# A change to a kernel

A Trainium2 kernel in raw Bass. Each change is traced through the code before it is run; then its result is given, and at the end why.

## The inputs

From the reference program:

~~~python
D_MODEL = 1024
BATCH = 1
SEQ = 512
DEPTH = 2
GRID_W = 64
CTX_LEN = 256
HEAD_DIM = 64
A_HEADS = 4
A_VDIM = 2 * HEAD_DIM
B_HEADS = 8
B_KV_HEADS = 2
C_HEADS = D_MODEL // HEAD_DIM
NA_WIN_H = 8
NA_WIN_W = 16
RPB_H = 2 * NA_WIN_H - 1
RPB_W = 2 * NA_WIN_W - 1
N_GROUPS = 4
EXPERTS_PER_GROUP = 8
N_EXPERTS = N_GROUPS * EXPERTS_PER_GROUP
TOP_K_INNER = 2
D_EXPERT = 512
MOE_BLOCK = 128
Q_BLOCK = 128
ROPE_THETA = 10000.0
N_EVEN = (DEPTH + 1) // 2
N_ODD = DEPTH // 2
DN_ALPHA = (2.0 * DEPTH) ** 0.25
DN_BETA = (8.0 * DEPTH) ** -0.25
A_QK = A_HEADS * 2 * HEAD_DIM
A_V = A_HEADS * A_VDIM
B_Q = B_HEADS * HEAD_DIM
B_KV = B_KV_HEADS * HEAD_DIM
EVEN_IN = 2 * A_QK + A_V + B_Q + 2 * B_KV
EVEN_OUT = A_V + B_Q
C_WIDTH = C_HEADS * HEAD_DIM
ODD_IN = 3 * C_WIDTH
kernel_name = "hybrid_diffattn_gqa_natten_hmoe_deepnorm"
_drawn_inputs = setup_inputs
def setup_inputs(seed: int = 0) -> dict:
    key = jax.random.key(seed)
    ks = jax.random.split(key, 21)
    D = D_MODEL
    def nrm(k, shape, scale):
        return jax.random.normal(k, shape, jnp.float32) * scale
    return {
        "x": nrm(ks[0], (BATCH, SEQ, D), 1.0),
        "c": nrm(ks[1], (BATCH, D), 1.0),
        "ctx": nrm(ks[2], (BATCH, CTX_LEN, D), 1.0),
        "c_ctx": nrm(ks[3], (D,), 1.0),
        "w_mod": nrm(ks[4], (DEPTH, D, 6 * D), 0.5 * D ** -0.5),
        "b_mod": nrm(ks[5], (DEPTH, 6 * D), 0.01),
        "ln_g": 1.0 + nrm(ks[6], (DEPTH, 2, D), 0.02),
        "ln_b": nrm(ks[7], (DEPTH, 2, D), 0.01),
        "w_in_even": nrm(ks[8], (N_EVEN, D, EVEN_IN), D ** -0.5),
        "w_out_even": nrm(ks[9], (N_EVEN, EVEN_OUT, D), DN_BETA * EVEN_OUT ** -0.5),
        "diff_lam": nrm(ks[10], (N_EVEN, 4, HEAD_DIM), 0.1),
        "diff_subln_g": 1.0 + nrm(ks[11], (N_EVEN, A_VDIM), 0.02),
        "gqa_qk_g": 1.0 + nrm(ks[12], (N_EVEN, 2, HEAD_DIM), 0.02),
        "w_in_odd": nrm(ks[13], (N_ODD, D, ODD_IN), D ** -0.5),
        "w_out_odd": nrm(ks[14], (N_ODD, C_WIDTH, D), DN_BETA * C_WIDTH ** -0.5),
        "na_rpb": nrm(ks[15], (N_ODD, C_HEADS, RPB_H, RPB_W), 0.02),
        "router_g": nrm(ks[16], (DEPTH, D, N_GROUPS), D ** -0.5),
        "router_e": nrm(ks[17], (DEPTH, D, N_EXPERTS), D ** -0.5),
        "w1": nrm(ks[18], (DEPTH, N_EXPERTS, D, D_EXPERT), D ** -0.5),
        "w3": nrm(ks[19], (DEPTH, N_EXPERTS, D, D_EXPERT), D ** -0.5),
        "w2": nrm(ks[20], (DEPTH, N_EXPERTS, D_EXPERT, D), DN_BETA * D_EXPERT ** -0.5),
    }
def setup_inputs(seed=0):
    import zlib
    import numpy as np
    out = dict(_drawn_inputs(seed))
    spreads = {}
    factors = {'ctx': 3.481,
     'b_mod': 8.0,
     'ln_b': 2.699,
     'diff_lam': 8.0,
     'diff_subln_g': 115.51,
     'gqa_qk_g': 38.775,
     'na_rpb': 200.0}
    for name, (base, spread) in spreads.items():
        noise = np.random.default_rng([zlib.crc32(name.encode()), seed]).standard_normal(out[name].shape)
        drawn = base * np.exp(spread * noise) if base else spread * noise
        out[name] = jnp.asarray(drawn.astype(out[name].dtype))
    for name, factor in factors.items():
        out[name] = (out[name] * factor).astype(out[name].dtype)
    return out
~~~

## The kernel

This version passes the check below. Parts that the changes do not touch are left out, as marked.

~~~python
import math
from contextlib import ExitStack
import concourse.bass as bass
from concourse import mybir
P = 128
D = 1024
KT = D // P
SEQ, CTX = 512, 256
NTOK = CTX + SEQ
NT = NTOK // P
NCT = CTX // P
DEPTH = 2
MOE_TOK = [NTOK, SEQ]
GRID_W, ROWS_N, WIN_W = 64, SEQ // 64, 16
RPB_H, RPB_W = 15, 31
HD = 64
NE, NG, EPG = 32, 4, 8
DE = 512
EVEN_IN, ODD_IN = 2304, 3072
ALPHA = (2.0 * DEPTH) ** 0.25
LAM_INIT = 0.8 - 0.6 * math.exp(0.0)
# ... lines 22 to 28 stand in the diff
C_ID, C_TRI, C_ONE, C_IOTA, C_PRIO, C_PRIO4, C_TOK, C_MASK = 0, 128, 256, 384, 416, 448, 452, 458
C_W = 458 + 34
SLOT = 12288
Q0, K0, V0, BK0, BV0, P0, PT0, RS0, RT0, RO0 = 0, 1536, 2304, 3072, 3840, 4608, 7680, 9216, 9728, 10240
WC0 = SLOT
WO0 = SLOT
TA0 = SLOT + 8192
H2T0, TMP0 = TA0, TA0 + 2048
class Steps:
    def __init__(self, eng, sem):
        self.eng, self.sem, self.base, self.n = eng, sem, 0, 0
    def did(self, ins):
        ins.then_inc(self.sem, 1)
        self.n += 1
    def settle(self):
        self.eng.wait_ge(self.sem, self.base + self.n)
    def then(self, ins):
        self.did(ins)
        self.settle()
# ... lines 48 to 53 left out
def build(nc, A, out):
    f32, i32 = mybir.dt.float32, mybir.dt.int32
    ALU, ACT, AX = mybir.AluOpType, mybir.ActivationFunctionType, mybir.AxisListType
    ds = bass.ds
    ctx = ExitStack()
# ... lines 59 to 66 left out
    SKEW = LR + 7 * RPB_W + 15 + 32
    skew_d = dram("rpb_skewed", [P * SKEW + 64])
    with ctx:
        def sb(name, shape, dt=f32):
            return ctx.enter_context(nc.sbuf_tensor(name, shape, dt))
        sems = {}
        def S(name):
            if name not in sems:
                sems[name] = ctx.enter_context(nc.semaphore(name))
            return sems[name]
        X = sb("X", [P, NT, D])
        HT = sb("HT", [P, KT, NTOK])
        OO = sb("OO", [P, NT, D])
        ROWS = sb("ROWS", [P, 8, D])
        BIG = sb("BIG", [P, 2 * SLOT])
        CO = sb("CO", [P, C_W])
# ... lines 83 to 87 left out
        SUBG = sb("SUBG", [P, P])
        LAM = sb("LAM", [P, 4])
# ... lines 90 to 102 stand in the diff
        IDX = sb("IDX", [P, NB], i32)
        IDT = sb("IDT", [P, NB], i32)
        PB = ctx.enter_context(nc.psum_tensor("PB", [P, 8, 512], f32))
        PF = PB[:, :, :].rearrange("p b n -> p (b n)")
        HF = HT[:, :, :].rearrange("p k n -> p (k n)")
        OF = OO[:, :, :].rearrange("p k n -> p (k n)")
        ident = CO[:, C_ID:C_ID + P]
# ... lines 110 to 119 left out
        LMV = OF[:, 544:800].rearrange("p (a n) -> p a n", a=4)
        LMT = OF[:, 800:928].rearrange("p (a n) -> p a n", a=2)
# ... lines 122 to 133 stand in the diff
        WO = [BIG[:, WO0 + 4096 * n:WO0 + 4096 * (n + 1)].rearrange("p (k n) -> p k n", k=KT) for n in range(2)]
        TAB = BIG[:, TA0:TA0 + 2304].rearrange("p (a t s n) -> p a t s n", a=3, t=NT, s=2)
        RAW = BIG[:, 9216:9216 + 2 * 256].rearrange("p (s n) -> p s n", s=2)
# ... lines 137 to 143 stand in the diff
        XG = [HF[:, 1024 * u:1024 * (u + 1)] for u in range(2)]
        XT = [HF[:, 2048 + 768 * u:2048 + 768 * (u + 1)].rearrange("p (k n) -> p k n", k=KT) for u in range(2)]
# ... lines 146 to 148 left out
        YG = [OF[:, 2048 * (u + 1):2048 * (u + 2)].rearrange("p (k n) -> p k n", k=2) for u in range(2)]
        def grid(n, w=NE):
# ... lines 151 to 159 stand in the diff
        def wait(eng, what, l, n):
            eng.wait_ge(S(what), n + l * LAYER0.get(what, 0) + CREDIT.get(what, 0))
# ... lines 162 to 164 left out
        def overflow(eng, l, body):
            wait(eng, "routed", l, 1)
# ... lines 167 to 176 left out
        PIECES = [(NCT, slice(0, 64), 0), (NCT, slice(64, P), GRID_W - 8)] + [
            (NCT + j, slice(0, P), 16 * j - 8) for j in range(1, 4)]
        def cols(rows, col, part):
            n = (part.stop - part.start) // ROWS_N
            return rows.rearrange("(r c) d -> c r d", c=GRID_W)[col:col + n, :, :]
# ... lines 182 to 184 left out
        MOE_TILES = tiles_of
        PER_MAP = ("scores", "max", "exp")
        UNIT_STEPS = PER_MAP + ("probs_T", "pt_a", "pt_d", "o", "o_out")
        class Phase:
            def __init__(self, name, iters, units, maps, local):
# ... lines 190 to 195 stand in the diff
            def wait(self, eng, what, n):
                eng.wait_ge(self.s(what), n + (self.before[what] if what in UNIT_STEPS else 0))
            def after(self, other):
                for w in UNIT_STEPS:
                    self.before[w] = other.before[w] + other.iters * other.nu * (other.maps if w in PER_MAP else 1)
                return self
            def nk(self, t):
                return CTX if (t < NCT) else NTOK
            def jt(self, t):
                if self.local:
                    return ([2, 5, 0, 1] if t == NCT else [t - 1, t, 0, 1]), 4
                return ([0, 1], 1) if t < NCT else ([0, 1, 2, 3, 4, 5], 4)
            def region(self, u, m):
                if self.local:
                    return u % 4
# ... lines 211 to 216 stand in the diff
        def _(sp):
            for l in range(DEPTH):
                wm = A["w_mod"][l].rearrange("(k p) n -> p k n", p=P)
                for i_ in ([None] if l else [0, None]):
                    if i_ == 0:
                        for u in range(3):
                            sp.dma_start(WM[u], wm[:, :, 512 * u:512 * (u + 1)]).then_inc(S(f"wmod_loaded{u}"), 16)
                        continue
                    lo = 0 if l else 1
                    with sp.Fori(lo, 4) as i:
                        for u in range(3):
                            sp.wait_ge(S("wmod_used"), 12 * l + i * 3 + (u - 2))
                            sp.dma_start(WM[u], wm[:, :, ds(i * 1536 + 512 * u, 512)]).then_inc(S(f"wmod_loaded{u}"), 16)
            def head_weights(ph, src, parts, cols):
                with sp.Fori(0, ph.iters // 2) as i2:
                    for b in range(2):
                        i = i2 * 2 + b
                        ph.wait(sp, "w_free", i + 1)
                        for dst, width, start, step in parts:
# ... lines 236 to 242 stand in the diff
                w1 = A["w1"][l].rearrange("e (k p) f -> e p k f", p=P)
                w3 = A["w3"][l].rearrange("e (k p) f -> e p k f", p=P)
                w2 = A["w2"][l].rearrange("e (k p) f -> e p k f", p=P)
                def load(e, u, up, down):
                    sp.dma_start(W1[u], w1[e]).then_inc(up, 16)
                    sp.dma_start(W3[u], w3[e]).then_inc(up, 16)
# ... lines 249 to 257 left out
                def block_weights(b, q):
                    ex = sp.value_load(OVI[0:1, l, ds(b, 1)], min_val=0, max_val=NE - 1)
                    sp.wait_ge(S("over_free"), q + 1 + l)
                    sp.dma_start(W1[0], w1[ds(ex, 1)].rearrange("e p k f -> (e p) k f")).then_inc(S("over_loaded"), 16)
                    sp.dma_start(W3[0], w3[ds(ex, 1)].rearrange("e p k f -> (e p) k f")).then_inc(S("over_loaded"), 16)
                    sp.dma_start(W2[0], w2[ds(ex, 1)].rearrange("e p k f -> (e p) k f")).then_inc(S("over_loaded"), 16)
                overflow(sp, l, block_weights)
            we = A["w_in_even"][0].rearrange("(k p) n -> p k n", p=P)
            wd = A["w_in_odd"][0].rearrange("(k p) n -> p k n", p=P)
# ... lines 267 to 273 stand in the diff
            w_out(1, A["w_out_odd"][0].rearrange("(k p) n -> p k n", p=P))
            experts(1)
            for n, t in enumerate(tiles_of[1]):
                wait(sp, "x_new", 1, n + 1)
                for t_, half, col in PIECES:
                    if t_ == t:
                        sp.dma_start(cols(out[0], col, half), X[half, t, :]).then_inc(S("stored"), 16)
            sp.wait_ge(S("stored"), 16 * len(PIECES))
        @block.tensor
        def _(pe):
            mm = nc.tensor.matmul
            tr = nc.tensor.transpose
# ... lines 286 to 317 left out
            def project_rows(ph, i, w, width, trs):
                def mms(t):
                    if t >= 2:
                        ph.wait(pe, "pj_out", 6 * i + t - 1)
                    for k in range(KT):
                        last = mm(PB[:, 6 + t % 2, 0:width], HT[:, k, P * t:P * (t + 1)], w[:, k, 0:width],
                                  start=k == 0, stop=k == KT - 1)
                    last.then_inc(ph.s("pj"), 1)
                def trans(t):
                    ph.wait(pe, "rope", 6 * i + t + 1)
# ... lines 328 to 341 stand in the diff
                        ph.wait(pe, "exp", (ph.nu * i + u) * 2)
                    if ph.local and u >= 4:
                        ph.wait(pe, "max", ph.nu * i + u - 3)
                    if ph.maps == 1 and not ph.local and u >= 2:
# ... lines 346 to 352 stand in the diff
                            mm(PB[:, r, P:2 * P], qt, kt[:, CTX + P * b:CTX + P * (b + 1)], start=True, stop=True)
                            last = mm(PB[:, r, 256:512], qt, kt[:, 0:CTX], start=True, stop=True)
# ... lines 355 to 398 left out
            def w_free(ph):
                for _ in range(2):
                    pe.nop(nofuse=True).then_inc(ph.s("w_free"), 1)
            def loop(ph, body):
                with pe.Fori(0, ph.iters // 2) as i2:
                    for b in range(2):
                        body(i2 * 2 + b, i2, b)
            def rows_iter(ph, width, trs, nw, kt, v):
                def body(i, i2, b):
                    ph.wait(pe, f"w_loaded{b}", (i2 + 1) * 16 * nw)
                    project_rows(ph, i, WC[b], width, trs)
                    ph.wait(pe, "qk_out", 6 * (i + 1))
                    pe.nop(nofuse=True).then_inc(ph.s("w_free"), 1)
                    attention(ph, i, kt, v)
                return body
# ... lines 414 to 436 left out
            def stage_c(l):
                tl = tiles_of[l]
                n_t = len(tl)
                nth = [0]
                def bank45(src, ready):
                    ready()
                    if nth[0]:
                        wait(pe, "cTa", l, nth[0])
                        wait(pe, "cTd", l, nth[0])
                    for k in range(KT):
                        last = tr(PB[:, 4 + k // 4, P * (k % 4):P * (k % 4 + 1)], src[:, P * k:P * (k + 1)], ident)
                    last.then_inc(S("cT"), 1)
# ... lines 449 to 455 stand in the diff
                    wait(pe, "cTa", l, done)
                    wait(pe, "cTd", l, done)
                    if n >= 2:
                        wait(pe, "mix_used", l, n - 1)
# ... lines 460 to 464 left out
                    last.then_inc(S("mix"), 1)
                def route(n, done):
                    wait(pe, "cTa", l, done)
                    wait(pe, "cTd", l, done)
                    if n >= 2:
                        wait(pe, "lg_out", l, n - 1)
# ... lines 471 to 477 stand in the diff
                h_done = {}
# ... lines 479 to 491 left out
            def ranks(l):
                tl = MOE_TILES[l]
# ... lines 494 to 561 left out
            pe.wait_ge(S("mod_ready"), 2)
            w_free(PA)
# ... lines 564 to 573 stand in the diff
            ranks(0)
            experts(0)
# ... lines 576 to 579 left out
            for name in ("up_free", "down_free"):
                pe.nop(nofuse=True).then_inc(S(name), 1)
# ... lines 582 to 585 left out
        def _(act):
            fn = nc.scalar.activation
            act.nop(nofuse=True).then_inc(S("y_a"), CREDIT["y_a"])
            act.dma_start(CO[:, :], A["consts"]).then_inc(S("const_loaded"), 16)
            act.dma_start(CROW[0:KT, :], A["c"].rearrange("o (k p) -> (o k) p", p=P)).then_inc(S("c_loaded"), 16)
            act.dma_start(CROW[KT:2 * KT, :], A["c_ctx"].rearrange("(k p) -> k p", p=P)).then_inc(S("c_loaded"), 16)
            for l in range(DEPTH):
                act.dma_start(BM[l], A["b_mod"][l].partition_broadcast(2)).then_inc(S("bmod_loaded"), 16)
            act.dma_start(X[:, 0:NCT, :], A["ctx"][0].rearrange("(t p) d -> p t d", p=P)).then_inc(S("ctx_loaded"), 16)
            for t, half, col in PIECES:
                act.dma_start(X[half, t, :], cols(A["x"][0], col, half)).then_inc(S("x_loaded"), 16)
            act.dma_start(TAB[:, 0, :, :, :], A["rope"]).then_inc(S("rope_loaded"), 16)
            act.dma_start(QG[:, :, :].rearrange("p a n -> p (a n)"), A["gqa_qk_g"][0].rearrange("a n -> (a n)").partition_broadcast(P)).then_inc(S("small_loaded"), 16)
            act.dma_start(SUBG[:, :], A["diff_subln_g"][0].partition_broadcast(P)).then_inc(S("small_loaded"), 16)
            act.dma_start(LMV[:, :, :].rearrange("p a n -> p (a n)"), A["diff_lam"][0].rearrange("a n -> (a n)").partition_broadcast(P)).then_inc(S("small_loaded"), 16)
            act.wait_ge(S("c_T"), 1)
            fn(SC[:, :, :], PB[:, 7, 0:2 * KT].rearrange("p (m k) -> p k m", m=2), ACT.Silu).then_inc(S("silu_c"), 1)
            act.wait_ge(S("lam_dots"), 1)
            fn(LAM[:, 0:2], LAM[:, 0:2], ACT.Exp).then_inc(S("lam_exp"), 1)
            for l in range(DEPTH):
                act.wait_ge(S("mod_rows"), 2 * (l + 1))
                act.dma_start(mod_d[l].rearrange("(m j) p -> m (j p)", m=2), BM[l]).then_inc(S("mod_stored"), 16)
# ... lines 608 to 623 left out
            def modulate(l, n):
                m = m_of(n)
                wait(act, "xT", l, n + 1)
                for k in range(KT):
                    src = PB[:, 2 * (n % 2) + k // 4, P * (k % 4):P * (k % 4 + 1)]
                    dst = HT[:, k, P * n:P * (n + 1)]
                    if l and n == NCT:
                        src, dst = src.rearrange("p (a n) -> p a n", a=2), edge(HT[:, k, CTX:NTOK])
                    elif l and n > NCT:
                        dst = HT[:, k, P * n - HD:P * (n + 1) - HD]
# ... lines 634 to 636 left out
            def stage_f(l):
# ... lines 638 to 642 left out
                def scale(n):
# ... lines 644 to 661 left out
            def project_rows(ph, i, wqk, vdst, kdst, qdst, b0):
                def take(t):
                    ph.wait(act, "pj", 6 * i + t + 1)
                    if t >= 2:
# ... lines 666 to 676 stand in the diff
                        n = 1
                    if kdst is not None:
                        last = fn(kdst[:, P * t:P * (t + 1)], PB[:, 4 + t % 2, P * n:P * (n + 1)], ACT.Copy)
                    last.then_inc(ph.s("qk_out"), 1)
                for t in range(NT):
                    take(t)
                    if t:
                        give(t - 1)
                give(NT - 1)
            def attention(ph, i):
                def exps(u):
                    t, s = ph.units[u]
                    g = ph.nu * i + u
                    if u >= 2 and not ph.local:
                        ph.wait(act, "probs_T", g - 1)
                    if u >= 4:
                        ph.wait(act, "o_out", g - 3)
                    for m in range(ph.maps):
                        r = ph.region(u, m)
                        ph.wait(act, "max", ph.maps * g + m + 1)
                        nm = NMX[:, u % 4, m:m + 1]
                        if ph.local:
                            fn(PR4[:, u % 4, :], PR4[:, u % 4, :], ACT.Exp, bias=nm,
                               accum_out=SUM[:, u % 4, 0:1]).then_inc(ph.s("exp"), 1)
                        else:
                            n = ph.nk(t)
                            dst = PR[:, u % 2, m, 0:n] if ph.maps == 2 else PR1[:, u % 2, 0:n]
                            fn(dst, PF[:, 512 * r:512 * r + n], ACT.Exp, bias=nm,
                               accum_out=SUM[:, u % 4, m:m + 1]).then_inc(ph.s("exp"), 1)
                def take(u):
                    t, s = ph.units[u]
                    g = ph.nu * i + u
                    js, n0 = ph.jt(t)
                    ph.wait(act, "probs_T", g + 1)
                    if u >= 2:
                        ph.wait(act, "o", g - 1)
                    fn(PT[:, u % 2, 0:n0, :], PB[:, 4 + (u % 2 if ph.local else 0), 0:P * n0].rearrange("p (j n) -> p j n", j=n0), ACT.Copy
                       ).then_inc(ph.s("pt_a"), 1)
                exps(0)
                for u in range(ph.nu):
                    if u + 1 < ph.nu:
                        exps(u + 1)
                    take(u)
            def stage_c(l):
                tl = tiles_of[l]
# ... lines 722 to 794 left out
                modulate(0, n)
            def half(ph, body):
# ... lines 797 to 804 stand in the diff
            routing(0)
            experts(0)
# ... lines 807 to 834 left out
        def _(po):
# ... lines 836 to 840 left out
            for start, first, n in ((0, 0, LR), (-8, 0, 8), (LR, 0, 16)):
                dst = bass.AP(skew_d.tensor, 8 + start, [[8 * SKEW + 1, 16], [SKEW + RPB_W, 8], [1, n]])
# ... lines 843 to 845 left out
            for l in range(DEPTH):
                po.dma_start(tab_d[l].rearrange("(r b) o -> r (b o)", b=NB), IDX[0:CAP, :]).then_inc(S("tab_zero"), 16)
            po.wait_ge(S("tab_zero"), 32)
            po.wait_ge(S("mhalf"), 1)
            def root(what, n, lo, hi, src):
                po.wait_ge(S(f"{what}_ms"), n)
                tt(src[:, lo:hi], src[:, lo:hi], MHALF[:, 0:hi - lo], ALU.pow).then_inc(S(f"{what}_root"), 1)
            def roots(what, count):
# ... lines 854 to 869 stand in the diff
                wait(po, "scattered", l, 32 * len(tl))
                po.dma_start(IDX[0:CAP, :], tab_d[l].rearrange("(r b) o -> r (b o)", b=NB)).then_inc(S("slots"), 16)
                wait(po, "h2_stored", l, 16 * len(tl))
                wait(po, "tokens", l, 1)
                def gather(col, u, s_ix, n_ix, s_x):
                    nc.gpsimd.tensor_copy(IX[0:CAP, u:u + 1], IDT[0:CAP, ds(col, 1)]).then_inc(S(s_ix), 1)
# ... lines 876 to 935 left out
        def _(ve):
# ... lines 937 to 951 left out
            for a in range(2):
                g = QG[:, a, :]
                st.did(v.tensor_tensor(TAB[:, 1 + a, :, 0, :], TAB[:, 0, :, 0, :], g.unsqueeze(1).to_broadcast([P, NT, HD]), ALU.mult))
                for half in range(2):
                    gs = g.rearrange("p (b h n) -> p b h n", b=2, h=2)[:, :, 1 - half, :]
                    dst = TAB[:, 1 + a, :, 1, :].rearrange("p t (b h n) -> p t b h n", b=2, h=2)[:, :, :, half, :]
# ... lines 958 to 979 left out
            def rope(ph, i, t, tab, groups, norm):
                w = HD * groups
# ... lines 982 to 994 stand in the diff
                    sn = TAB[:, tab, t, 1, :].rearrange("p (b h n) -> p b h n", b=2, h=2)[:, :, half, :]
                    dst = r2.rearrange("p g (b h n) -> p g b h n", b=2, h=2)[:, :, :, half, :]
                    st.did(v.tensor_tensor(dst, xs, sn.unsqueeze(1).to_broadcast([P, groups, 2, 16]), ALU.mult))
# ... lines 998 to 1004 stand in the diff
                    v.tensor_tensor(dst, r1, MS[:, 0:groups].unsqueeze(2).to_broadcast([P, groups, HD]), ALU.mult).then_inc(ph.s("rope"), 1)
                else:
                    v.tensor_tensor(dst, r1, r2, ALU.add).then_inc(ph.s("rope"), 1)
            def attention(ph, i, col):
                def maxima(u):
                    t, s = ph.units[u]
                    g = ph.nu * i + u
                    if u >= 4:
                        ph.wait(ve, "max", ph.maps * (g - 3))
                    for m in range(ph.maps):
                        r = ph.region(u, m)
                        ph.wait(ve, "scores", ph.maps * g + m + 1)
                        if ph.local:
# ... lines 1018 to 1020 left out
                            st.then(v.tensor_tensor_reduce(out=PR4[:, u % 4, :], in0=PB[:, r, :], in1=GT[:, s, 1 if t == NCT else 0, :],
                                                           scale=1.0, scalar=BIG_NEG, op0=ALU.add, op1=ALU.max,
# ... lines 1023 to 1084 left out
            def stage_c(l):
                tl = tiles_of[l]
# ... lines 1087 to 1098 left out
                for n in range(n_t + 2):
# ... lines 1100 to 1103 left out
                    if n < n_t:
# ... lines 1105 to 1109 left out
                        v.tensor_tensor(TMP[:, 512:1024], PB[:, 2 * (n % 2) + 1, :], ROWS[:, ROW_G + m, 512:1024], ALU.mult
                                        ).then_inc(S("mix_used"), 1)
                        wait(ve, "mix_used", l, n + 1)
# ... lines 1113 to 1115 left out
                        v.tensor_tensor(OO[:, t, :], OO[:, t, :], ROWS[:, ROW_SH + m, :], ALU.add).then_inc(S("h2"), 1)
            def routing(l):
                T = len(MOE_TILES[l])
                wait(ve, "lg_out", l, T)
# ... lines 1120 to 1127 stand in the diff
                def first_max(x, w, pr, oh, m):
                    st.then(v.tensor_reduce(m, x, AX.X, ALU.max))
# ... lines 1130 to 1134 left out
                v.tensor_tensor(GE, lg, b3(small[:, 0, :], NG), ALU.subtract).then_inc(S("gmax"), 1)
# ... lines 1136 to 1142 left out
                v.tensor_tensor(BOTH, OH1, OH2, ALU.add).then_inc(S("chosen"), 1)
                v.tensor_tensor(GATE[:, 1, 0:T], small[:, 2, :], small[:, 1, :], ALU.subtract).then_inc(S("top2"), 1)
# ... lines 1145 to 1148 left out
                st.then(v.tensor_tensor(small[:, 4, :], small[:, 4, :], small[:, 3, :], ALU.mult))
                st.then(v.reciprocal(GATE[:, 0, 0:T], small[:, 4, :]))
# ... lines 1151 to 1170 stand in the diff
                st.then(v.tensor_scalar(BLK, BLK, float(NE - 1), None, ALU.add))
                st.then(v.tensor_scalar(T1, J, 1.0, None, ALU.min))
# ... lines 1173 to 1175 left out
                st.then(v.scalar_tensor_tensor(out=RANK, in0=J, scalar=-float(CAP), in1=RANK, op0=ALU.mult, op1=ALU.add))
                st.then(v.scalar_tensor_tensor(out=J, in0=RANK, scalar=float(NB), in1=T1, op0=ALU.mult, op1=ALU.add))
# ... lines 1178 to 1185 stand in the diff
                st.then(v.tensor_reduce(ov[:, 0, 0:16], big, AX.X, ALU.add))
                st.then(v.tensor_scalar(ov[:, 0, 0:16], ov[:, 0, 0:16], float(NE - 1), None, ALU.min))
                st.did(v.tensor_copy(OVI[0:1, l, 0:16], ov[0:1, 0, 0:16]))
                st.settle()
                v.tensor_copy(OVI[0:1, l, 16:17], END[0:1, NE - 1:NE]).then_inc(S("routed"), 1)
                wait(ve, "slots", l, 16)
                v.tensor_scalar(IDT[0:CAP, :], IDX[0:CAP, :], 1, None, ALU.arith_shift_right).then_inc(S("tokens"), 1)
# ... lines 1193 to 1235 left out
            def stage_f(l):
                wait(ve, "rowsf", l, 64)
                tl = tiles_of[l]
# ... lines 1239 to 1257 left out
                    v.tensor_scalar(MV[:, 0:1], MV[:, 2:3], MV[:, 1:2], -1.0, ALU.mult, ALU.mult).then_inc(S("lnf_moved"), 1)
# ... lines 1259 to 1269 left out
            def loop(ph, per, body):
                with ve.Fori(0, ph.iters) as i:
                    st.enter(i, per)
                    body(i)
                st.leave(ph.iters)
            def a_body(i):
                for t in range(NT):
# ... lines 1277 to 1298 stand in the diff
            clear_q()
            stage_f(0)
# ... lines 1301 to 1310 left out
def shape_constants():
# ... lines 1312 to 1320 left out
    col = np.arange(P)[:, None] // ROWS_N
# ... lines 1322 to 1325 left out
    half = HD // 2
# ... lines 1327 to 1331 left out
    rope = np.zeros((P, NT, 2, HD), np.float32)
# ... lines 1333 to 1350 left out
~~~

## The check

Each version is built for the chip and then run in the instruction-level simulator with its race detector on. The run must end, and the outputs must be finite and agree with the reference within bounds. A version can fail by a data race, a semaphore race, a deadlock, NaN or inf, wrong values, a read of memory that it has not written, or a refusal by the build. The simulator fills memory that was never written with NaN and refuses most reads of bytes that still belong to an earlier tile. The race detector takes semaphore waits and drains, with what follows from them, as order. Queue order serves between TensorE's matmuls and transposes, except in the row-tile case below; on another engine it does not order a compute instruction's write after an earlier compute instruction's read, whatever the distance. It also counts as data races, when nothing orders them, two engines on one PSUM bank and 32-partition quadrant, reads included; two matmuls from different row tiles of one tiling mode into one bank and quadrant; and two Pool instructions in which different Q7 cores both read or both write the same 16 partitions, the cores being counted from each operand's start partition. A wait on an engine's compute instruction covers its earlier compute instructions. Most reads of SBUF or PSUM bytes last written under another tensor's name are refused, padding included.

## Change 1, to the kernel above

~~~diff
--- before.py
+++ after.py
@@ -22,7 +22,8 @@
 EPS = 1e-6
 BIG_NEG = -1.0e30
 CAP = 96
-JMAX = (NTOK - 1) // CAP
+MUL = (1 << 16) // CAP + 1
+assert all((r * MUL) >> 16 == r // CAP for r in range(NTOK))
 NOV = (2 * NTOK - 1) // CAP
 NB = NE + NOV
 EMPTY = 1 << 20
@@ -90,13 +91,14 @@
         NMX = sb("NMX", [P, 4, 4])
         SUM = sb("SUM", [P, 4, 4])
         RCP = sb("RCP", [P, 4, 4])
-        MS = sb("MS", [P, 8])
-        SUBMS = sb("SUBMS", [P, 2, NT])
+        MS = sb("MS", [P, 16])
+        SUBMS = sb("SUBMS", [P, 2, 4])
         BN = sb("BN", [P, 2, 6])
         MV = sb("MV", [P, 4])
         MHALF = sb("MHALF", [P, 8])
         GATE = sb("GATE", [P, 2, NT])
         ADI = sb("ADI", [P, 2, NT], i32)
+        RJ = sb("RJ", [P, NT + 1, NE], i32)
         IX = sb("IX", [P, 2], i32)
         IY = sb("IY", [P, 2], i32)
         OVI = sb("OVI", [1, DEPTH, 20], i32)
@@ -122,12 +124,17 @@
         QG = OF[:, 928:1056].rearrange("p (a n) -> p a n", a=2)
         QT = BIG[:, Q0:Q0 + 1536].rearrange("p (s n) -> p s n", s=2)
         KTr, V = BIG[:, K0:K0 + 768], BIG[:, V0:V0 + 768].rearrange("p (t n) -> p t n", t=NT)
-        BK, BV = BIG[:, BK0:BK0 + 768], BIG[:, BV0:BV0 + 768].rearrange("p (t n) -> p t n", t=NT)
+        BV = BIG[:, BV0:BV0 + 768].rearrange("p (t n) -> p t n", t=NT)
+        BK = BIG[:, P0 + 1536:P0 + 3072].rearrange("p (s n) -> p s n", s=2)
+        QQ = BIG[:, 0:3072].rearrange("p (i n) -> p i n", i=4)
+        QC = BIG[:, RS0:RS0 + 768]
+        WQ = BIG[:, WC0 + 3072:WC0 + 7168].rearrange("p (k n) -> p k n", k=KT)
         PR = BIG[:, P0:P0 + 3072].rearrange("p (u m n) -> p u m n", u=2, m=2)
         PT = BIG[:, PT0:PT0 + 1536].rearrange("p (u j n) -> p u j n", u=2, j=6)
         RS = BIG[:, RS0:RS0 + 512].rearrange("p (u n) -> p u n", u=2)
         RT = BIG[:, RT0:RT0 + 512].rearrange("p (u n) -> p u n", u=2)
         RO = BIG[:, RO0:RO0 + 512].rearrange("p (u n) -> p u n", u=2)
+        RSW, RTW, ROW = (BIG[:, RS0 + 1024 * a:RS0 + 1024 * (a + 1)].rearrange("p (u n) -> p u n", u=2) for a in range(3))
         PR1 = BIG[:, P0:P0 + 1536].rearrange("p (u n) -> p u n", u=2)
         PR4 = BIG[:, P0:P0 + 2048].rearrange("p (u n) -> p u n", u=4)
         WC = [BIG[:, WC0 + 3072 * u:WC0 + 3072 * (u + 1)].rearrange("p (k n) -> p k n", k=KT) for u in range(2)]
@@ -137,7 +144,7 @@
         GT = BIG[:, 9728:9728 + 2048].rearrange("p (s a n) -> p s a n", s=2, a=2)
         H2T = BIG[:, H2T0:H2T0 + 2048].rearrange("p (u k n) -> p u k n", u=2, k=KT)
         TMP = BIG[:, TMP0:TMP0 + 1024]
-        SQ = BIG[:, TMP0 + 1024:TMP0 + 1792].rearrange("p (t n) -> p t n", t=NT)
+        SQ = BIG[:, TMP0 + 1024:TMP0 + 1536].rearrange("p (h n) -> p h n", h=4)
         W1 = [BIG[:, SLOT * u:SLOT * u + 4096].rearrange("p (k n) -> p k n", k=KT) for u in range(2)]
         W3 = [BIG[:, SLOT * u + 4096:SLOT * u + 8192].rearrange("p (k n) -> p k n", k=KT) for u in range(2)]
         W2 = [BIG[:, SLOT * u + 8192:SLOT * u + 12288].rearrange("p (k n) -> p k n", k=4) for u in range(2)]
@@ -151,9 +158,9 @@
             return OF[:, 2048 + 192 * n:2048 + 192 * n + NT * w].rearrange("p (t e) -> p t e", t=NT)
         ROW_G, ROW_SC, ROW_SH, ROW_LG, ROW_LB = 0, 2, 4, 6, 7
         LAYER0 = dict(cT=12, cTa=12, cTd=12, chosen=1, down_free=NE + 2, down_loaded0=8 * NE, down_loaded1=8 * NE, gexp=1, gmax=1,
-                      h2_stored=16 * NT, h2=NT, hTa=NT, y_scaled=NT, lnf_moved=NT, lnf_done=NT, hx=NE, ix=NE, iy=NE, tokens=1, lg_out=NT, lg=NT, mix_used=NT, mix=NT, ranks=1,
+                      h2_stored=16 * NT, h2=NT, hTa=NT, addressed=2, y_scaled=NT, lnf_moved=NT, lnf_done=NT, hx=NE, ix=NE, iy=NE, tokens=1, lg_out=NT, lg=NT, mix_used=NT, mix=NT, ranks=1,
                       routed=1, rowsf=64, rows=128, rw_loaded=32, scattered=32 * NT, sg=NE, slots=16, texp=1, top2=1,
-                      up1=NE, up_free=NE + 2, up_loaded0=16 * NE, up_loaded1=16 * NE, wo_free=1, wo_loaded=32, xTa=NE, xTd=NE,
+                      up1=NE, up_free=NE + 2, up_loaded0=16 * NE, up_loaded1=16 * NE, wo_loaded=32, xTa=NE, xTd=NE,
                       xT=NT, x_new=NT, xgT=NE, xg0=8 * NE, xg1=8 * NE, y_all=1, y_a=NE, y_d=NE, y_stored0=8 * NE,
                       y_stored1=8 * NE, yg_used=NT, yg0=8 * NT, yg1=8 * NT, ln_ms=NT, ln_root=NT, lnf_ms=NT, lnf_root=NT)
         CREDIT = dict(y_a=1, y_d=1)
@@ -190,6 +197,7 @@
                 self.name, self.iters, self.units, self.maps, self.local = name, iters, units, maps, local
                 self.nu = len(units)
                 self.ahead = 2 if local else 1
+                self.rs, self.rt, self.ro = (RSW, RTW, ROW) if name in ("kv", "q0") else (RS, RT, RO)
                 self.before = dict.fromkeys(UNIT_STEPS, 0)
             def s(self, what):
                 return S(f"att_{what}" if what in UNIT_STEPS else f"{self.name}_{what}")
@@ -211,6 +219,7 @@
                 return 2 * m if self.maps == 2 else 2 * (u % 2)
         PA = Phase("a0", 4, [(t, 0) for t in range(NT)], 2, False)
         PBB = Phase("b0", 4, [(t, s) for s in range(2) for t in range(NT)], 1, False).after(PA)
+        KV, QP = Phase("kv", 1, [], 1, False), Phase("q0", 1, [], 1, False)
         PN = Phase("n1", 8, [(t, s) for s in range(2) for t in range(NCT, NT)], 1, True).after(PBB)
         block = ctx.enter_context(nc.Block())
         @block.sync
@@ -236,7 +245,10 @@
                             sp.dma_start(WC[b][:, :, dst:dst + width], src[:, :, ds(start + i * step, width)]
                                          ).then_inc(ph.s(f"w_loaded{b}"), 16)
             def w_out(l, src):
-                wait(sp, "wo_free", l, 1)
+                if l == 0:
+                    sp.wait_ge(S("wo_free"), 1)
+                else:
+                    sp.wait_ge(S("n1_w_free"), 2 + PN.iters)
                 for n in range(2):
                     sp.dma_start(WO[n], src[:, :, 512 * n:512 * (n + 1)]).then_inc(S("wo_loaded"), 16)
             def experts(l):
@@ -267,7 +279,9 @@
             head_weights(PA, we, [(0, 128, 0, 128), (128, 128, 512, 128), (256, 128, 1024, 128)], 384)
             sp.wait_ge(S("a0_w_free"), 6)
             sp.dma_start(WC[0][:, :, 0:256], we[:, :, 2048:2304]).then_inc(S("kv_loaded"), 16)
-            head_weights(PBB, we, [(0, 64, 1536, 64), (64, 64, 1792, 64)], 128)
+            for h in range(8):
+                sp.dma_start(WQ[:, :, P * (h % 4) + HD * (h // 4):][:, :, 0:HD], we[:, :, 1536 + HD * h:1536 + HD * (h + 1)]
+                             ).then_inc(S("wq_loaded"), 16)
             w_out(0, A["w_out_even"][0].rearrange("(k p) n -> p k n", p=P))
             experts(0)
             head_weights(PN, wd, [(0, 128, 0, 128), (128, 128, 1024, 128), (256, 128, 2048, 128)], 384)
@@ -328,14 +342,14 @@
                     if t >= 2:
                         ph.wait(pe, "qk_out", 6 * i + t - 1)
                     for n in range(trs):
-                        last = tr(PB[:, 4 + t % 2, P * n:P * (n + 1)], RO[:, t % 2, P * n:P * (n + 1)], ident)
+                        last = tr(PB[:, 4 + t % 2, P * n:P * (n + 1)], ph.ro[:, t % 2, P * n:P * (n + 1)], ident)
                     last.then_inc(ph.s("qk_T"), 1)
                 for t in range(NT):
                     mms(t)
                     if t:
                         trans(t - 1)
                 trans(NT - 1)
-            def attention(ph, i, kt, v):
+            def attention(ph, i, keys, v, q=None):
                 def scores(u):
                     t, s = ph.units[u]
                     if ph.maps == 2 and u >= 1:
@@ -346,7 +360,8 @@
                         ph.wait(pe, "exp", ph.nu * i + u - 1)
                     for m in range(ph.maps):
                         r = ph.region(u, m)
-                        qt = QT[:, m if ph.maps == 2 else s, P * (t - (NCT if ph.local else 0)):][:, 0:P]
+                        qt = (q if q is not None else QT[:, m if ph.maps == 2 else s, :])[:, P * (t - (NCT if ph.local else 0)):][:, 0:P]
+                        kt = keys if q is None else keys[:, s, :]
                         if ph.local:
                             a, b = (j - NCT for j in ph.jt(t)[0][0:2])
                             mm(PB[:, r, 0:P], qt, kt[:, CTX + P * a:CTX + P * (a + 1)], start=True, stop=True)
@@ -449,7 +464,7 @@
                     nth[0] += 1
                     return nth[0]
                 def o_t(n):
-                    return bank45(OO[:, tl[n], :], (lambda: pe.wait_ge(S("o_normed"), PA.iters)) if l == 0 else (lambda: None))
+                    return bank45(OO[:, tl[n], :], (lambda: pe.wait_ge(S("o_normed"), n + 1)) if l == 0 else (lambda: None))
                 def h_t(n):
                     return bank45(OO[:, tl[n], :], lambda: wait(pe, "h2", l, n + 1))
                 def mix(n, done):
@@ -471,7 +486,6 @@
                     for k in range(KT):
                         last = mm(PB[:, 6 + n % 2, 0:NG + NE], H2T[:, n % 2, k, :], RW[:, k, :], start=k == 0, stop=k == KT - 1)
                     last.then_inc(S("lg"), 1)
-                pe.nop(nofuse=True).then_inc(S("wo_free"), 1)
                 o_done = {0: o_t(0)}
                 wait(pe, "wo_loaded", l, 32)
                 wait(pe, "rw_loaded", l, 32)
@@ -564,10 +578,15 @@
             stage_a(0)
             loop(PA, rows_iter(PA, 384, 2, 3, KTr, V))
             pe.wait_ge(S("kv_loaded"), 16)
-            project_rows(Phase("kv", 1, [], 1, False), 0, WC[0], 256, 1)
+            project_rows(KV, 0, WC[0], 256, 1)
             pe.wait_ge(S("kv_qk_out"), 6)
-            w_free(PBB)
-            loop(PBB, rows_iter(PBB, 128, 1, 2, BK, BV))
+            pe.wait_ge(S("wq_loaded"), 16 * 8)
+            project_rows(QP, 0, WQ, 512, 4)
+            pe.wait_ge(S("q0_qk_out"), NT)
+            pe.nop(nofuse=True).then_inc(S("wo_free"), 1)
+            with pe.Fori(0, PBB.iters) as i:
+                pe.wait_ge(S("q_copied"), i + 1)
+                attention(PBB, i, BK, BV, QC)
             for name in ("up_free", "down_free"):
                 pe.nop(nofuse=True).then_inc(S(name), 1)
             stage_c(0)
@@ -666,11 +685,18 @@
                         ph.wait(act, "rope", 6 * i + t - 1)
                     if vdst is not None:
                         fn(vdst[:, t, :], PB[:, 6 + t % 2, wqk:wqk + P], ACT.Copy)
-                    fn(RS[:, t % 2, 0:wqk], PB[:, 6 + t % 2, 0:wqk], ACT.Copy).then_inc(ph.s("pj_out"), 1)
+                    fn(ph.rs[:, t % 2, 0:wqk], PB[:, 6 + t % 2, 0:wqk], ACT.Copy).then_inc(ph.s("pj_out"), 1)
                 def give(t):
                     ph.wait(act, "qk_T", 6 * i + t + 1)
                     n = 0
-                    if qdst is not None:
+                    if ph is QP:
+                        last = fn(QQ[:, :, P * t:P * (t + 1)], PB[:, 4 + t % 2, :].rearrange("p (i n) -> p i n", i=4), ACT.Copy,
+                                  scale=HD ** -0.5)
+                    elif ph is KV:
+                        for s in range(2):
+                            h = slice(HD * s, HD * (s + 1))
+                            last = fn(BK[h, s, P * t:P * (t + 1)], PB[h, 4 + t % 2, 0:P], ACT.Copy)
+                    elif qdst is not None:
                         for s in range(2):
                             h = slice(HD * s, HD * (s + 1))
                             last = fn(qdst[h, s, P * t:P * (t + 1)], PB[h, 4 + t % 2, 0:P], ACT.Copy, scale=HD ** -0.5)
@@ -797,8 +823,12 @@
                 with act.Fori(0, ph.iters) as i:
                     body(i)
             half(PA, lambda i: (project_rows(PA, i, 256, V, KTr, QT, 0), attention(PA, i)))
-            project_rows(Phase("kv", 1, [], 1, False), 0, 128, BV, BK, None, 0)
-            half(PBB, lambda i: (project_rows(PBB, i, 128, None, None, QT, 0), attention(PBB, i)))
+            project_rows(KV, 0, 128, BV, None, None, 0)
+            project_rows(QP, 0, 512, None, None, None, 0)
+            def pair(i):
+                fn(QC.unsqueeze(1), QQ[:, ds(i, 1), :], ACT.Copy).then_inc(S("q_copied"), 1)
+                attention(PBB, i)
+            half(PBB, pair)
             stage_c(0)
             act.wait_ge(S("h2"), NT)
             rows_f(0)
@@ -854,16 +884,15 @@
                 with po.Fori(0, count) as n:
                     root(what, n + 1, 0, 2, MS)
             roots("kv", NT)
-            with po.Fori(0, PBB.iters) as i:
-                root("sub", i + 1, 0, NT, SUBMS[:, 1, :])
-                for t in range(NT):
-                    root("b0", i * NT + (t + 1), 0, 2, MS)
+            for t in range(NT):
+                root("q0", t + 1, 0, 8, MS)
+                root("sub", t + 1, 0, 4, SUBMS[:, 1, :])
             def layer(l):
                 tl = tiles_of[l]
                 for n in range(len(tl)):
                     root("ln", n + 1 + l * NT, 1, 2, MV)
-                wait(po, "routed", l, 1)
                 for k in range(2):
+                    wait(po, "addressed", l, k + 1)
                     for n in range(len(tl)):
                         po.indirect_dma_start(tab_d[l], bass.IndirectOffsetOnAxis(ap=ADI[:, k, n:n + 1], axis=0),
                                               TOKI[:, k, n:n + 1], None).then_inc(S("scattered"), 16)
@@ -982,13 +1011,13 @@
                 if t:
                     ph.wait(ve, "rope", 6 * i + t)
                 ph.wait(ve, "pj_out", 6 * i + t + 1)
-                x = RS[:, t % 2, 0:w].rearrange("p (g n) -> p g n", g=groups)
-                r1 = RT[:, 0, 0:w].rearrange("p (g n) -> p g n", g=groups)
-                r2 = RT[:, 1, 0:w].rearrange("p (g n) -> p g n", g=groups)
+                x = ph.rs[:, t % 2, 0:w].rearrange("p (g n) -> p g n", g=groups)
+                r1 = ph.rt[:, 0, 0:w].rearrange("p (g n) -> p g n", g=groups)
+                r2 = ph.rt[:, 1, 0:w].rearrange("p (g n) -> p g n", g=groups)
                 if norm:
                     st.then(v.tensor_tensor(r1, x, x, ALU.mult))
-                    st.then(v.tensor_reduce(MS[:, 4:4 + groups], r1, AX.X, ALU.add))
-                    v.tensor_scalar(MS[:, 0:groups], MS[:, 4:4 + groups], 1.0 / HD, EPS, ALU.mult, ALU.add).then_inc(ph.s("ms"), 1)
+                    st.then(v.tensor_reduce(MS[:, 8:8 + groups], r1, AX.X, ALU.add))
+                    v.tensor_scalar(MS[:, 0:groups], MS[:, 8:8 + groups], 1.0 / HD, EPS, ALU.mult, ALU.add).then_inc(ph.s("ms"), 1)
                 st.did(v.tensor_tensor(r1, x, TAB[:, tab, t, 0, :].unsqueeze(1).to_broadcast([P, groups, HD]), ALU.mult))
                 for half in range(2):
                     xs = x.rearrange("p g (b h n) -> p g b h n", b=2, h=2)[:, :, :, 1 - half, :]
@@ -998,7 +1027,7 @@
                 st.settle()
                 if t >= 2:
                     ph.wait(ve, "qk_T", 6 * i + t - 1)
-                dst = RO[:, t % 2, 0:w].rearrange("p (g n) -> p g n", g=groups)
+                dst = ph.ro[:, t % 2, 0:w].rearrange("p (g n) -> p g n", g=groups)
                 if norm:
                     st.then(v.tensor_tensor(r1, r1, r2, ALU.add))
                     ph.wait(ve, "root", 6 * i + t + 1)
@@ -1120,8 +1149,8 @@
                 wait(ve, "h2_stored", l, 16 * T)
                 g = lambda n: grid(n)[:, 0:T, :]
                 lg, le = LG[:, 0:T, 0:NG], LG[:, 0:T, NG:NG + NE]
-                OH1, OH2, BOTH, MSK, T1, RANK = g(0), g(1), g(2), g(3), g(4), g(5)
-                GE, GOH, J = grid(6, NG)[:, 0:T, :], grid(7, NG)[:, 0:T, :], g(8)
+                OH1, OH2, BOTH, MSK, T1 = g(0), g(1), g(2), g(3), g(4)
+                GE, GOH = grid(6, NG)[:, 0:T, :], grid(7, NG)[:, 0:T, :]
                 small = OF[:, 2048 + 192 * 10:2048 + 192 * 10 + 8 * T].rearrange("p (a t) -> p a t", a=8)
                 b3 = lambda a, w: a.unsqueeze(2).to_broadcast([P, T, w])
                 row = lambda a, w=NE: a.unsqueeze(1).to_broadcast([P, T, w])
@@ -1151,20 +1180,22 @@
                 st.then(v.tensor_tensor(GATE[:, 1, 0:T], GATE[:, 1, 0:T], GATE[:, 0, 0:T], ALU.mult))
                 wait(ve, "ranks", l, 1)
                 ov = OF[:, 2048 + 192 * 10 + 48:2048 + 192 * 10 + 48 + 5 * NE].rearrange("p (a e) -> p a e", a=5)
-                CNT, NOVE, END, BLK, ZERO = (ov[:, a, :] for a in range(5))
-                BEFORE = g(9)
+                _, _, END, BLK, ZERO = (ov[:, a, :] for a in range(5))
+                RC = OF[:, 4352:4352 + 224].rearrange("p (t e) -> p t e", e=NE)[:, 0:T + 1, :]
+                RCJ = OF[:, 4608:4608 + 224].rearrange("p (t e) -> p t e", e=NE)[:, 0:T + 1, :]
+                BEFORE = OF[:, 4864:4864 + 224].rearrange("p (t e) -> p t e", e=NE)[:, 0:T + 1, :]
+                st.did(v.memset(ZERO, 1.0))
                 st.then(v.memset(BEFORE[:, 0, :], 0.0))
                 for n in range(1, T + 1):
-                    dst = BEFORE[:, n, :] if n < T else CNT
-                    st.then(v.tensor_tensor(dst, BEFORE[:, n - 1, :], PB[:, 6, 256 + NE * (n - 1):256 + NE * n], ALU.add))
-                st.did(v.tensor_tensor(RANK.rearrange("p t e -> p (t e)"), BEFORE.rearrange("p t e -> p (t e)"), PB[:, 6, 0:NE * T], ALU.add))
-                st.did(v.memset(NOVE, 0.0))
-                st.did(v.memset(J, 0.0))
-                st.did(v.memset(ZERO, 1.0))
-                st.settle()
-                for j in range(1, JMAX + 1):
-                    st.then(v.scalar_tensor_tensor(out=NOVE, in0=CNT, scalar=float(j * CAP), in1=NOVE, op0=ALU.is_gt, op1=ALU.add))
-                    st.then(v.scalar_tensor_tensor(out=J, in0=RANK, scalar=float(j * CAP), in1=J, op0=ALU.is_ge, op1=ALU.add))
+                    st.then(v.tensor_tensor(BEFORE[:, n, :], BEFORE[:, n - 1, :], PB[:, 6, 256 + NE * (n - 1):256 + NE * n], ALU.add))
+                st.did(v.tensor_tensor(RC[:, 0:T, :].rearrange("p t e -> p (t e)"), BEFORE[:, 0:T, :].rearrange("p t e -> p (t e)"),
+                                       PB[:, 6, 0:NE * T], ALU.add))
+                st.then(v.tensor_scalar(RC[:, T, :], BEFORE[:, T, :], -1.0, 0.0, ALU.add, ALU.max))
+                st.then(v.tensor_scalar(RCJ, RC, float(MUL), None, ALU.mult))
+                st.then(v.tensor_copy(RJ[:, 0:T + 1, :], RCJ))
+                st.then(v.tensor_scalar(RJ[:, 0:T + 1, :], RJ[:, 0:T + 1, :], 16, None, ALU.arith_shift_right))
+                st.then(v.tensor_copy(RCJ, RJ[:, 0:T + 1, :]))
+                RANK, J, NOVE = RC[:, 0:T, :], RCJ[:, 0:T, :], RCJ[:, T, :]
                 st.then(v.tensor_tensor_scan(END, ZERO, NOVE, 0.0, ALU.mult, ALU.add))
                 st.then(v.tensor_tensor(BLK, END, NOVE, ALU.subtract))
                 st.then(v.tensor_tensor(BLK, BLK, iota, ALU.subtract))
@@ -1178,8 +1209,8 @@
                 for k, oh in enumerate((OH1, OH2)):
                     st.then(v.tensor_tensor(MSK, J, oh, ALU.mult))
                     st.then(v.tensor_reduce(small[:, 5, :], MSK, AX.X, ALU.add))
-                    st.then(v.tensor_copy(ADI[:, k, 0:T], small[:, 5, :]))
-                st.settle()
+                    v.tensor_copy(ADI[:, k, 0:T], small[:, 5, :]).then_inc(S("addressed"), 1)
+                    wait(ve, "addressed", l, k + 1)
                 big = OF[:, 2048:2048 + 16 * NE].rearrange("p (b e) -> p b e", b=16)
                 st.then(v.tensor_tensor(big, END.unsqueeze(1).to_broadcast([P, 16, NE]),
                                         iota[:, 0:16].unsqueeze(2).to_broadcast([P, 16, NE]), ALU.is_le))
@@ -1277,22 +1308,25 @@
                     rope(PA, i, t, 0, 4, False)
                 attention(PA, i, lambda i, s: i * P)
             def b_body(i):
-                o = OO[:, :, ds(i * P, P)]
+                attention(PBB, i, lambda i, s: i * HD + 512 + 256 * s)
+            def norm_heads(t):
+                o = OO[:, t, 0:512].rearrange("p (h n) -> p h n", h=4)
                 st.then(v.tensor_tensor(SQ, o, o, ALU.mult))
                 st.then(v.tensor_reduce(SUBMS[:, 0, :], SQ, AX.X, ALU.add))
                 v.tensor_scalar(SUBMS[:, 1, :], SUBMS[:, 0, :], 1.0 / P, EPS, ALU.mult, ALU.add).then_inc(S("sub_ms"), 1)
-                for t in range(NT):
-                    rope(PBB, i, t, 1, 2, True)
-                ve.wait_ge(S("sub_root"), i + 1)
-                st.then(v.tensor_tensor(o, o, SUBMS[:, 1, :].unsqueeze(2).to_broadcast([P, NT, P]), ALU.mult))
-                v.tensor_tensor(o, o, SUBG[:, :].unsqueeze(1).to_broadcast([P, NT, P]), ALU.mult).then_inc(S("o_normed"), 1)
-                attention(PBB, i, lambda i, s: i * HD + 512 + 256 * s)
+                ve.wait_ge(S("sub_root"), t + 1)
+                st.then(v.tensor_tensor(o, o, SUBMS[:, 1, :].unsqueeze(2).to_broadcast([P, 4, P]), ALU.mult))
+                v.tensor_tensor(o, o, SUBG[:, :].unsqueeze(1).to_broadcast([P, 4, P]), ALU.mult).then_inc(S("o_normed"), 1)
             loop(PA, NT * 3 + NT * 4, a_body)
-            kv = Phase("kv", 1, [], 1, False)
+            st.did(v.memset(BK[HD:P, 0, :], 0.0))
+            st.then(v.memset(BK[0:HD, 1, :], 0.0))
             for t in range(NT):
-                rope(kv, 0, t, 2, 2, True)
+                rope(KV, 0, t, 2, 2, True)
             ve.wait_ge(S("kv_rope"), NT)
-            loop(PBB, 3 + NT * 6 + 12 * 2, b_body)
+            for t in range(NT):
+                rope(QP, 0, t, 1, 8, True)
+                norm_heads(t)
+            loop(PBB, 12 * 2, b_body)
             stage_c(0)
             routing(0)
             experts(0)
~~~

### Trace

1. The diff, in order.
- JMAX goes; MUL = 683 arrives with an assert.
- MS widens to 16, SUBMS narrows to [2,4]; RJ (i32) is new.
- New BIG views: BK 6144..7680, QQ 0..3072, QC 9216..9984, WQ 15360..19456, RSW/RTW/ROW 9216..12288. SQ becomes four heads.
- LAYER0 gains `addressed=2` and loses wo_free. Phase gains rs/rt/ro. QP is a new phase, and the kv phase now has the shared name KV.
- sp: w_out(1) waits on `n1_w_free`; eight WQ loads bump wq_loaded.
- pe: transposes read ph.ro; attention takes `q`; o_t waits per token tile; q is projected once, then a loop waits on q_copied.
- act: give gets QP and KV branches; `pair` copies QQ to QC.
- po: q0 and sub roots alternate; scatters wait on `addressed`.
- ve: wide rope, BK memsets, norm_heads, new rank arithmetic.

2. Does WQ land on weights still in use? WC[1] is 15360..18432. `w_free(ph)` gives 2 and each of four PA iterations adds 1 after `qk_out`, so sp's wait for `a0_w_free` 6 means every PA projection has ended. WQ ends at 19456, below TAB at 20480. WC[0], which holds the kv weights, ends at 15360. PE waits for 16*8 = 128 on wq_loaded, which is all eight DMAs. WO overwrites both only after PE's `q0_qk_out` wait and wo_free. Those spans are safe.

3. Head layout. Head h goes to column 128*(h%4)+64*(h//4): head 0 to 0, head 4 to 64, head 3 to 384, head 7 to 448. Block i therefore holds heads i and i+4. BK[:,0] has key head 0 in rows 0..63 and zeros above; BK[:,1] has the reverse. The output column i*64+512+256*s puts head 0 at 512 and head 7 at 960. The values match.

4. Could the BK memsets hit live PR? BK is PR's u=1 half. After the PA loop, ve has taken the last o outputs, and PE's o follows its transposes of PR, which wait for probs, and that follows exp. PE reads BK after kv_qk_out, and the memsets are settled before the kv ropes that lead there. PR1 ends at 6144. Nothing collides.

5. Wide staging. RSW[1] is 9728..10240, PA's old RT; RTW covers PA's RO. Act reaches KV after waits on the final PA maxima and transposes, later than the PA ropes. During QP, take(t) for t>=2 waits for rope t-1, so RSW[t%2] has been consumed. ROW[t%2] is reused only after qk_T for t-2. MS uses 0..7 and 8..15; po's root reads eight MHALF values. The ve order, q0 ms t then sub ms t, equals the po order for t = 0, 3 and 5. No cycle appears.

6. Step counts. Each PBB body now holds only attention: 12 units at two steps, as `12 * 2` says. norm_heads and QP ropes lie outside the loop and increment straight-line counts. norm_heads writes OO columns 0..511 while PBB writes 512 and up.

7. Who orders act's own read of QQ? The last act instruction of QP, give(5), is `fn(QQ[:, :, P * t:P * (t + 1)], PB[:, 4 + t % 2, :]...)` with t = 5. It writes columns 640..767 of all four blocks and increments q0_qk_out to 6. Next comes `half(PBB, pair)`, whose body shown is `with act.Fori(0, ph.iters) as i: body(i)`. For i = 0 its first instruction is `fn(QC.unsqueeze(1), QQ[:, ds(i, 1), :], ACT.Copy)`, reading block 0, columns 0..767. Give(5)'s bytes 640..767 are among them.

8. Is there a wait between them? Before give(5), act waits for q0_qk_T 6, which says PE's transposes are done, not act's write. PE does wait for q0_qk_out 6, but act waits on nothing that follows that wait before pair(0): the first such wait, on max inside exps(0), comes after the copy. No drain is printed. Give(4)'s write is in the same state: act's later wait for q0_qk_T 6 reaches back to ROPE and transpose inputs, and PE's transpose t=5 waits only on qk_out 4, covering gives 0..3. So columns 512..767 are both unprotected.

9. Does queue order close it? The check grants queue order only between TensorE's matmuls and transposes, the row-tile case apart. The Trainium skill, in its VectorE page, reports that consecutive same-engine read-after-write can see stale data, and names a ScalarE accumulator result used as the next op's scale as stale. ACT's strict FIFO is thus no data fence. Neither a loop head nor the dynamic slice is printed as one; ve's own `ve.wait_ge(S("kv_rope"), NT)` stands where a similar handoff was made explicit.

10. Later trips: pair(1) reads block 1. By then act has waited on maxima of iteration 0, whose scores follow q_copied 1, an act instruction after give(5). That orders QQ. QC's overwrite in pair(1) follows act's wait for the last probs_T, later than all scores. Only the first trip is exposed.

11. Routing. With count 97, (97-1)*683 >> 16 = 1; with 0, max gives 0; with rank 767, 767*683 = 523861 >> 16 = 7, equal to 767//96. The products stay below 2^24, so fp32 holds them exactly. RC, RCJ and BEFORE lie at 4352..4576, 4608..4832 and 4864..5088, clear of the grids and ov (ending 4176). For T=4, RC[:,4,:] is the count row. Each is written before its read.

12. Address handoff: ADI's k column set increments `addressed` to k+1, and layer 1 adds 2. po waits for the same number before scattering. MSK and small are rewritten only after the settled reads and the addressed wait. For w_out(1), n1_w_free 2+8 = 10 means all eight PN projections are finished.

13. Weighing: layout, counts and routing hold. The read in pair(0) of QQ bytes written by act's last two gives has no semaphore path, on every schedule. The forecast is a data race on QQ, reported ahead of any wrong value.

Verdict before the run: it fails with a data race (chance of passing: 8 in 100).

### Result

The version failed with a data race.

~~~text
RaceCondition: Single-core race (core 0)
READ(BIG) without proper synchronization with prior op WRITE(BIG) which is Activation instruction #304, but this READ is only synchronized with Activation instructions through #303.
Prior Instruction I-3968 : ACT Activation wait:S[q0_qk_T]>=5 out=[dt.float32@BIG_set+512:[[24576, 128], [768, 4], [1, 128]]] in=[dt.float32@PB_set+2048:[[4096, 128], [1, 512]], 0, 0.125, 0] func=ActivationFunctionType.Copy  update:S[q0_qk_out]++1
Current Instruction I-3982 : ACT Activation out=[dt.float32@BIG_set+9216:[[24576, 128], [1, 768]]] in=[dt.float32@BIG_set:R[Activation_tmp_3980][[24576, 128], [1, 768]], 0, 1, 0] func=ActivationFunctionType.Copy  update:S[q_copied]++1
~~~

## Trying a fix

Step 8 found it: #304, which waits for `q0_qk_T` 5, is `give(4)`; its write at BIG+512 lies inside the 768 columns that the copy to 9216 reads. `give(5)` is equally exposed. The act queue needs a wait for `q0_qk_out` at `NT`, once, before `half(PBB, pair)`.

~~~diff
--- before.py
+++ after.py
@@ -829,4 +829,5 @@
                 fn(QC.unsqueeze(1), QQ[:, ds(i, 1), :], ACT.Copy).then_inc(S("q_copied"), 1)
                 attention(PBB, i)
+            act.wait_ge(S("q0_qk_out"), NT)
             half(PBB, pair)
             stage_c(0)
~~~

Each `give` of QP adds one to `q0_qk_out`, so the count of 6 covers every write to QQ before the first copy. All six increments come from instructions already queued ahead of the wait, and PE feeds them without needing `q_copied`, so no cycle arises. Later copies were already ordered. What remains is a second fault hidden behind this one, most likely in the routing arithmetic or in the left-out lines of the attention. Chance of passing: 82 in 100.

The patched version passed the check.

The pass confirms that the wait on `q0_qk_out` closes the race and that neither routing nor left-out attention code trips this check; the patched version was not run on a chip. It cures the fault: the copy now starts after all six gives have completed. The check asked for no other wait.

## Why change 1 failed

The check states the deciding rule: it takes waits and drains, with what follows from them, as order, and queue order only between TensorE's matmuls and transposes, the row-tile case apart, so a ScalarE read of bytes that ScalarE wrote needs order from a semaphore wait or a drain. Before the change these activations filled QT, which only PE read, after `ph.wait(pe, "qk_out", 6 * (i + 1))`.

The chip is unclear. The Trainium skill's VectorE page measures stale same-engine reads and says that one intervening op removes them on VectorE; its ScalarE case is an accumulator output used as scale. Here `give(5)` lies between `give(4)` and the copy, and writes three more blocks after block 0.

The trace in hindsight. Steps 7 to 9 decided it, and their conclusion held.

Step 8 is false in "PE's transpose t=5 waits only on qk_out 4": `trans(5)` also waits on rope 6, which reaches take(5)'s `pj_out` and likely explains the message's #303. The conclusion stands, since take(5) is queued before give(4).

The other recounts hold: 2+4 = 6, 2+8 = 10, 767*683 = 523861, ov ending at 4176.

Steps 4 and 6 rest on left-out lines of ve's attention, and step 12 on a left-out `w_free(PN)`. The patched version keeps these parts, and the check raises nothing there. Step 9's staleness remains an inference for ScalarE tensor data.

To carry over. When a change makes an engine other than TensorE read a buffer that its own earlier instructions filled, look for a drain, or for a wait by that engine that follows from the last of those writes, directly or through another engine. A wait by PE alone on the writes' semaphore, or the engine's own wait on the writes' inputs, does not cover it.
